# A change to a kernel

A Trainium2 kernel in Tile. Each change is traced through the code before it is run; then its result is given, and at the end why.

## The inputs

From the reference program:

~~~python
D_MODEL = 1024
BATCH = 1
SEQ = 1024
DEPTH = 1
PLE_DIM = 256
D_FF = 2816
EPS = 1e-6
GLA_HEADS = 4
GLA_DK = 128
GLA_DV = 256
GLA_LOWRANK = 16
GLA_TAU = 16.0
GLA_CHUNK = 64
DSA_HEADS = 8
DSA_LATENT = 128
IDX_HEADS = 8
IDX_DIM = 64
TOPK_MAX = 256
Q_BLOCK = 128
REL_BUCKETS = 32
REL_MAX_DIST = 128
IN_SIZES = (
    GLA_HEADS * GLA_DK,
    GLA_HEADS * GLA_DK,
    GLA_HEADS * GLA_DV,
    GLA_HEADS * GLA_DV,
    GLA_LOWRANK,
    DSA_HEADS * DSA_LATENT,
    DSA_LATENT,
    IDX_HEADS * IDX_DIM,
    IDX_DIM,
    IDX_HEADS,
    2 * D_MODEL,
)
D_IN = sum(IN_SIZES)
kernel_name = "gla_dsa_parallel_hybrid_macaron"
_drawn_inputs = setup_inputs
def setup_inputs(seed: int = 0) -> dict:
    key = jax.random.key(seed)
    ks = jax.random.split(key, 24)
    L, D, F = DEPTH, D_MODEL, D_FF
    def dense(k, shape, fan_in):
        return jax.random.normal(k, shape, jnp.float32) * (fan_in ** -0.5)
    def gain(k, shape):
        return 1.0 + 0.05 * jax.random.normal(k, shape, jnp.float32)
    return {
        "x": jax.random.normal(ks[0], (BATCH, SEQ, D), jnp.float32),
        "p": jax.random.normal(ks[1], (DEPTH, BATCH, SEQ, PLE_DIM), jnp.float32),
        "ffn1_norm": gain(ks[2], (L, D)),
        "ffn1_w_in": dense(ks[3], (L, D, 2 * F), D),
        "ffn1_w_out": dense(ks[4], (L, F, D), F),
        "mix_norm": gain(ks[5], (L, D)),
        "mix_w_in": dense(ks[6], (L, D, D_IN), D),
        "gla_alpha_w": dense(ks[7], (L, GLA_LOWRANK, GLA_HEADS * GLA_DK), GLA_LOWRANK),
        "gla_alpha_b": 0.1 * jax.random.normal(ks[8], (L, GLA_HEADS * GLA_DK), jnp.float32),
        "gla_out_norm": gain(ks[9], (L, GLA_HEADS * GLA_DV)),
        "gla_w_out": dense(ks[10], (L, GLA_HEADS * GLA_DV, D), GLA_HEADS * GLA_DV),
        "ckv_norm": gain(ks[11], (L, DSA_LATENT)),
        "dsa_w_out": dense(ks[12], (L, DSA_HEADS * DSA_LATENT, D), DSA_HEADS * DSA_LATENT),
        "rel_bias": 0.5 * jax.random.normal(ks[13], (REL_BUCKETS, DSA_HEADS), jnp.float32),
        "mix_w_out": dense(ks[14], (L, D, D), D),
        "ffn2_norm": gain(ks[15], (L, D)),
        "ffn2_w_in": dense(ks[16], (L, D, 2 * F), D),
        "ffn2_w_out": dense(ks[17], (L, F, D), F),
        "ple_norm": gain(ks[18], (L, D)),
        "ple_w_gate": dense(ks[19], (L, D, D), D),
        "ple_w_proj": dense(ks[20], (L, PLE_DIM, D), PLE_DIM),
        "final_norm": gain(ks[21], (D,)),
    }
def setup_inputs(seed=0):
    import zlib
    import numpy as np
    out = dict(_drawn_inputs(seed))
    spreads = {}
    factors = {'gla_alpha_b': 4.714,
     'gla_out_norm': 11.206,
     'ckv_norm': 8.0,
     'ffn2_norm': 3.299,
     'ple_norm': 55.328}
    for name, (base, spread) in spreads.items():
        noise = np.random.default_rng([zlib.crc32(name.encode()), seed]).standard_normal(out[name].shape)
        drawn = base * np.exp(spread * noise) if base else spread * noise
        out[name] = __import__('jax').numpy.asarray(drawn.astype(out[name].dtype))
    for name, factor in factors.items():
        out[name] = (out[name] * factor).astype(out[name].dtype)
    return out
~~~

## The kernel

This version passes the check below. Parts that the changes do not touch are left out, as marked.

~~~python
import math
from contextlib import ExitStack
import numpy as np
import concourse.bass as bass
import concourse.tile as tile
from concourse import mybir
F32 = mybir.dt.float32
FR = mybir.dt.float32r
U8 = mybir.dt.uint8
I32 = mybir.dt.int32
AF = mybir.ActivationFunctionType
ALU = mybir.AluOpType
AX = mybir.AxisListType
NOSYNC = mybir.DependencyInfo(mybir.DependencyClass.NoSync, mybir.DependencyReason.DATA)
PSUM = bass.MemoryType.PSUM
DRAM = bass.MemoryType.DRAM
P = 128
T = 1024
KD = 8
NF = 22
KP = KD // 2
FP = NF // 2
ROLE = (0, 2, 1, 3)
SETS = [(ROLE[r], list(range(r))) for r in (1, 2, 3)]
SETS += [(ROLE[k % 4], list(range(k, k + 4))) for k in range(FP - 4)]
SETS += [(ROLE[k % 4], list(range(k, FP))) for k in (FP - 3, FP - 1, FP - 2, FP - 4)]
EARLY = 3
TURN = [(i + 3) % FP for i in range(FP)]
PLAIN = 3
EPS = 1e-6
TOPK_PACE = 8.4
FILL_EARLY = 0
AFTER = 3
H = 4
LEVELS = (1, 2, 4, 8, 16, 32, 64)
AH = 8
SCALE = 128.0 ** -0.5
LOW31 = 2 ** 31 - 1
TINY = 2.0 ** -126
SIGNED = 6
TOPK_ROUND = 5.0
FUTURE = -2.0e38
NEG = -1.0e30
SEVEN = (1, 6, 7, 5, 4, 2, 3)
BLOCK = {1: 0, 2: 1, 4: 2, 5: 3, 6: 4, 7: 5, 3: 6}
G1, GM, G2, GP, GF, GO = (8 * i for i in range(6))
GAB, GCK, NG = 48, 52, 53
MISC, IQ, DKV, GQ, GK, GV, DQ, GR, GT = 0, 1, 5, 6, 10, 14, 22, 30, 38
def F(ap):
    return ap.bitcast(F32)
class Layer:
    def __init__(self, tc, a):
        self.tc, self.nc, self.a = tc, tc.nc, a
        self.pe = None
        self.te, self.ve, self.ac, self.pl = (_InOrder(tc, getattr(tc.nc, e)) for e in ("tensor", "vector", "scalar", "gpsimd"))
    def pool(self, name, bufs=1, side=None, space=None):
        kw = {}
        if space is not None:
            kw["space"] = space
        if space is not DRAM:
            kw["reuse_waits"] = "tile"
        if side is not None:
            kw["side"] = side
        cm = self.tc.tile_pool(name=name, bufs=bufs, **kw)
        return cm
    def unit(self, pool, tag, name, dtype=F32, bufs=None, shape=(P, T)):
        kw = {} if bufs is None else {"bufs": bufs}
        return pool.tile(list(shape), dtype, tag=tag, name=name, **kw)
    def banks(self, **tags):
        if self.pe is not None:
            self.pe.close()
        self.pe = ExitStack()
        self.pp = self.pe.enter_context(self.pool("ps" + "".join(tags), space=PSUM))
        self.tags = tags
        self.turn = {"d": 0, "s": 0}
    def psum(self, shape, dtype, tag=None, name=None):
        if tag in self.tags:
            return self.pp.tile(shape, dtype, tag=tag, name=name, bufs=self.tags[tag])
        more = {"d": "e", "s": "t"}[tag]
        own = {"d": 2, "s": 1}[tag]
        n = own + self.tags.get(more, 0)
        i = self.turn[tag]
        self.turn[tag] = (i + 1) % n
        if i < own:
            return self.pg.tile(shape, dtype, tag=tag, name=name, bufs=own)
        return self.pp.tile(shape, dtype, tag=more, name=name, bufs=self.tags[more])
    def weight(self, src, kt, small=None, ac=None, eng=None):
        nc = self.nc
        def tile_(tag, dtype):
            if small is not None:
                return small.tile([P, kt * P], dtype, tag="m", name=tag)
            return self.wp.tile([P, kt * P], dtype, tag=tag, name=tag, bufs=2)
# ... lines 93 to 95 left out
        wl = tile_("wl", FR)
        (ac or nc.scalar).activation(wh, raw, AF.Copy)
        (eng or self.weng).tensor_tensor(wl, raw, F(wh), op=ALU.subtract)
        return wh, wl
    def dense(self, src, kt, xs, w=None, halves=(0, 1), te=None, mid=None):
        te = te or self.nc.tensor
        wh, wl = w or self.weight(src, kt)
        ps = {h: self.psum([P, 512], F32, tag="d", name="pd") for h in halves}
        for k in range(kt):
            xh, xl = xs[k]
            ks = slice(k * P, (k + 1) * P)
            for w, moving in ((wh, (xh, xl)), (wl, (xh,))):
                for h in halves:
                    hs = slice(h * 512, h * 512 + 512)
                    for x in moving:
                        te.matmul(ps[h], w[:, ks], x[:, hs],
                                         start=(k == 0 and w is wh and x is xh),
                                         stop=(k == kt - 1 and w is wl))
            if mid is not None and k == kt - 3:
                next(mid, None)
        return [(slice(h * 512, h * 512 + 512), ps[h]) for h in halves]
    def split(self, src, pool, tag, gain=None, ac=None, eng=None):
        ac, eng = ac or self.nc.scalar, eng or self.nc.vector
        xh = pool.tile([P, T], FR, tag=tag, name="xh")
        xl = pool.tile([P, T], FR, tag=tag, name="xl")
        if gain is None:
            ac.activation(xh, src, AF.Copy)
            eng.tensor_tensor(xl, src, F(xh), op=ALU.subtract)
        else:
            g = self.gains[:, gain:gain + 1]
            ac.activation(xh, src, AF.Copy, scale=g)
            eng.scalar_tensor_tensor(xl, src, g, F(xh), op0=ALU.mult, op1=ALU.subtract)
        return xh, xl
    def rfactor(self, ss, n, out, direct=True, c0=0, c1=8):
        for _ in self.rsteps(ss, n, out, self.nc.tensor, direct, c0, c1):
            pass
    def rsteps(self, ss, n, out, te, direct=True, c0=0, c1=8):
        nc = self.nc
        nb = c1 - c0
        r = self.rp.tile([P, 8], F32, tag="r8", name="r8", bufs=2)[:, :nb]
        for a in range(c0, c1, 4):
            pt = self.psum([P, 4, P], F32, tag="s", name="pstat")
            for c in range(4):
                te.transpose(pt[:, c, :], ss[:, (a + c) * P:(a + c + 1) * P], self.ident)
            nc.vector.tensor_reduce(r[:, a - c0:a - c0 + 4], pt, axis=AX.X, op=ALU.add)
        nc.vector.tensor_scalar(r, r, 1.0 / n, EPS, op0=ALU.mult, op1=ALU.add)
        nc.gpsimd.tensor_tensor(r, r, self.mhalf[:, :nb], op=ALU.pow)
        if direct:
            dg = ss[:, c0 * P:c1 * P]
            nc.vector.tensor_tensor(dg.rearrange("p (c t) -> p c t", c=nb),
                                    self.ident[:, None, :].broadcast_to([P, nb, P]),
                                    r[:, :, None].broadcast_to([P, nb, P]), op=ALU.mult)
            yield
            for a in range(0, nb * P, 512):
                ps = self.psum([P, 512], F32, tag="s", name="pr")
                te.matmul(ps, self.ones, dg[:, a:a + 512], start=True, stop=True)
                nc.scalar.activation(out[:, c0 * P + a:c0 * P + a + 512], ps, AF.Copy)
            return
        pt = self.psum([P, 512], F32, tag="s", name="pr")
        te.transpose(pt[:nb, :P], r, self.ident)
        rt = self.rp.tile([P, P], F32, tag="rt", name="rt", bufs=1)
        nc.vector.tensor_copy(rt[:nb, :], pt[:nb, :P])
        row = self.dr.tile([nb, P], F32, name="d_r")
# ... lines 159 to 161 left out
    def sums7(self, src, plain):
        nc = self.nc
        raw = self.wp.tile([P, 8, P], F32, tag="wr", name="wr", bufs=2)
        nc.sync.dma_start(raw[:, :4, :].rearrange("p a b -> p (a b)"), src)
        if not plain:
            a21, a11, a12, a22, s1, s2, s3, s4 = (raw[:, i, :] for i in range(8))
            add, sub = ALU.add, ALU.subtract
            for o, x, y, op in ((s1, a21, a22, add), (s2, s1, a11, sub), (s3, a11, a21, sub), (s4, a12, s2, sub)):
                self.pl.tensor_tensor(o, x, y, op=op)
        return raw, slice(0, 4) if plain else slice(1, 8)
    def split7(self, raw, use):
        nc = self.nc
        n = use.stop - use.start
        wh = self.wp.tile([P, n, P], FR, tag="wh", name="wh", bufs=2)
        wl = self.wp.tile([P, n, P], FR, tag="wl", name="wl", bufs=2)
        self.ac.activation(wh, raw[:, use, :], AF.Copy)
        self.ve.tensor_tensor(wl, raw[:, use, :], F(wh), op=ALU.subtract)
        return wh, wl
    def seven(self, w, xs, ps, first, last):
        wh, wl = w
        for p in SEVEN:
            i, x = BLOCK[p], xs[p]
            for ww, half in ((wh, 0), (wh, 1), (wl, 0)):
                self.te.matmul(ps[p], ww[:, i, :], x[:, half * 512:half * 512 + 512],
                                      start=first and ww is wh and half == 0, stop=last and ww is wl)
    def begin(self, steps):
        raws = [self.sums7(*steps[i]) for i in range(2)]
        ready = [self.split7(*r) for r in raws]
        return [self.sums7(*steps[2])], ready
    def part(self, src, pool, tag, eng, ac=None):
        o = pool.tile([P, T], FR, tag=tag, name="xo")
        (ac or self.ac).activation(o[:, :512], src, AF.Copy)
        eng.tensor_tensor(o[:, 512:], src, F(o[:, :512]), op=ALU.subtract)
        return o
    def diffs(self, pool, b1, b2, *eng):
        lo, hi = slice(0, 512), slice(512, 1024)
        t1, t2, t3, t4 = (pool.tile([P, 512], F32, tag="m", name="m") for _ in range(4))
        for e, o, x, y in zip(eng, (t1, t3, t2, t4), (b1[:, hi], b2[:, hi], b2[:, hi], b2[:, lo]),
                              (b1[:, lo], b1[:, hi], t1, t2)):
            e.tensor_tensor(o, x, y, op=ALU.subtract)
        return t1, t2, t3, t4
    def load(self, pool, src, *tiles):
        b = []
        for j in tiles:
            t = pool.tile([P, T], F32, tag="t", name="b")
            self.nc.sync.dma_start(t, src[j])
            b.append(t)
        return b
    def combine(self, ps, pool):
        m1, u2, u3 = (pool.tile([P, 512], F32, tag="m", name="m") for _ in range(3))
        self.ac.activation(m1, ps[1], AF.Copy)
        self.ve.tensor_tensor(u2, m1, ps[6], op=ALU.add)
        self.ve.tensor_tensor(u3, u2, ps[7], op=ALU.add)
        return m1, u2, u3
    def outputs(self, ps, pool, g, u):
        lo, hi = slice(0, 512), slice(512, 1024)
        m1, u2, u3 = self.combine(ps, pool)
        for o, x, p in ((u[:, hi], u3, 5), (g[:, hi], u2, 5), (u[:, lo], u3, 4), (g[:, lo], m1, 2),
                        (g[:, hi], g[:, hi], 3)):
            self.ve.tensor_tensor(o, x, ps[p], op=ALU.add)
    def ffn(self, hs, xs, R, w_in, w_out, gain, gain2, d, pool, xa, follow):
        nc = self.nc
        hid = d["hid"]
        R, rs = R
# ... lines 226 to 229 left out
        self.first, follow = [], list(follow)
        xin, ops, made = {}, {}, []
        def ahead():
            ready.append(self.split7(*raws.pop(0)))
            if steps[self.at:]:
                raws.append(self.sums7(*steps[self.at]))
                self.at += 1
        def m():
            return pool.tile([P, 512], F32, tag="m", name="m")
        def sums(b1, b2, eng):
            return self.diffs(pool, b1, b2, self.ve, self.pl, eng, self.pl)
        def load(src, *tiles):
            return self.load(pool, src, *tiles)
        def early(kp):
            b = []
            for j in (2 * kp, 2 * kp + 1):
                t = pool.tile([P, T], F32, tag="t", name="xs")
                self.ve.scalar_tensor_tensor(t, hs[j], self.gains[:, gain + j:gain + j + 1], R,
                                               op0=ALU.mult, op1=ALU.mult)
                nc.sync.dma_start(d["xn"][j], t)
                b.append(t)
            t1, t2, t3, t4 = sums(*b, self.pl)
            nc.sync.dma_start(d["t4"][kp], t4)
            yield
            xin[kp] = {p: self.part(t, pool, "xb", self.ve) for p, t in ((6, t2), (7, t3), (5, t1))}
        def late(kp):
            b1, b2 = load(d["xn"], 2 * kp, 2 * kp + 1)
            t4 = m()
            nc.sync.dma_start(t4, d["t4"][kp])
            for p, t in ((1, b1[:, lo]), (4, t4), (2, b2[:, lo]), (3, b2[:, hi])):
                xin[kp][p] = self.part(t, xa, "x", self.pl if p > 3 else self.ve)
        def parts(i, *todo):
            for p, t in todo:
                ops.setdefault(i, {})[p] = self.part(t, *((xa, "x") if p < 5 else (pool, "xb")), self.ve)
# ... lines 264 to 288 left out
        def banks(keys):
            return {p: self.psum([P, 512], F32, tag="d", name="pd") for p in keys}
        for f in range(NF):
            for kp in range(KP):
# ... lines 293 to 314 left out
                if kp == KP - 1:
                    g = pool.tile([P, T], F32, tag="t", name="g")
                    u = pool.tile([P, T], F32, tag="t", name="u")
# ... lines 318 to 374 left out
    def norm(self, hs, xs_pool, gain, tpool, ordered):
        nc = self.nc
        ve, ac, pl = (self.ve, self.ac, self.pl) if ordered else (nc.vector, nc.scalar, nc.gpsimd)
        xs = []
        parts = [self.unit(self.rp, "ss", "ss", bufs=1), self.unit(tpool, "t", "ss")]
        R = self.unit(self.rp, "R", "R", bufs=1)
        def take(j):
            xs.append(self.split(hs[j], xs_pool, "x", gain + j, ac, ve))
            ss = parts[j % 2]
            if j < 2:
                ac.activation(ss, hs[j], AF.Square)
            else:
                sq = self.unit(tpool, "t", "sq")
                ac.activation(sq, hs[j], AF.Square)
                (ve if j % 2 or j > 3 else pl).tensor_tensor(ss, ss, sq, op=ALU.add)
            if j == KD - 1:
                ve.tensor_tensor(parts[0], parts[0], parts[1], op=ALU.add)
        return xs, take, R, self.rsteps(parts[0], T, R, self.te)
    def run(self):
# ... lines 394 to 401 left out
        for nm, n in (("h", 8), ("q", 4), ("k", 4), ("v", 8), ("sgr", 8), ("dq", 8), ("gate", 16),
                      ("og", 8), ("od", 8), ("hid", NF), ("xn", KD)):
            d[nm] = [dr.tile([P, T], F32, name=f"d_{nm}{i}") for i in range(n)]
        d["t4"] = [dr.tile([P, 512], F32, name=f"d_t4{i}") for i in range(KP)]
        d["ts"] = [dr.tile([P, T], F32, name=f"d_ts{i}") for i in range(2 * EARLY)]
        d["dkv"] = dr.tile([P, T], F32, name="d_dkv")
        d["bias"] = dr.tile([P, AH, 256], F32, name="d_bias")
        d["rel"] = dr.tile([AH, 384], F32, name="d_rel")
# ... lines 410 to 416 left out
        self.gains = cp.tile([P, NG], F32, name="gains")
        nc.sync.dma_start(self.gains, a["gains"])
        self.first, self.at = self.begin([(a["w1i"][0, kp], True) for kp in range(3)]), 3
        hs = []
        for j in range(KD):
            hj = self.unit(fp, f"h{j}", f"h{j}")
            nc.sync.dma_start(hj, a["xT"][j])
            hs.append(hj)
        self.ident = cp.tile([P, P], F32, name="ident")
        nc.sync.dma_start(self.ident, a["consts"][:, 0:128])
        self.ones = cp.tile([P, P], F32, name="ones")
        nc.vector.memset(self.ones, 1.0)
        self.mhalf = cp.tile([P, 8], F32, name="mhalf")
        nc.vector.memset(self.mhalf, -0.5)
        xs, take, R, rs = self.norm(hs, xp, G1, fp, False)
        for j in range(KD):
            take(j)
        xs, R, rs = self.ffn(hs, xs, (R, rs), a["w1i"], a["w1o"], G1, GM, d, fp, xp, (a["wm"][MISC], a["wm"][IQ]))
        for j in range(KD):
            nc.sync.dma_start(d["h"][j], hs[j])
        ef.close()
        self.banks(e=2, t=3)
        ek = ExitStack()
        mk = ek.enter_context(self.pool("mk"))
        em = ExitStack()
        mv = em.enter_context(self.pool("mv", side="right"))
        self.mixer_in(xs, (R, rs), d, mk, mv)
        self.banks(qk=3, pv=1, t=1)
        ea = ExitStack()
        at = ea.enter_context(self.pool("at"))
        gates = [(GT + i, d["gate"][i], AF.Sigmoid) for i in range(16)]
        self.weave(self.latent(d, mk, at), self.project(gates[:16 - AFTER], xs, R, mv, te=self.te),
                   16 - AFTER, 36 * AH // 2, FILL_EARLY)
        ea.close()
        ek.close()
        ey = ExitStack()
        yp = ey.enter_context(self.pool("y", bufs=16))
        hp = ey.enter_context(self.pool("h2"))
        og, first = self.linear_parts(d, yp, hp)
        self.te.last = self.mark
        for _ in self.project(gates[16 - AFTER:], xs, R, mv, te=self.te):
            pass
        em.close()
        ex.close()
        self.banks(e=5)
        self.weng = nc.vector
        ef = ExitStack()
        fp = _Tagged(ef.enter_context(self.pool("f2")), {"xb": 12, "t": 4, "m": 7})
        hs, xs, R, rs = self.mixer_out(d, og, first, yp, hp, fp)
        xs, R, rs = self.ffn(hs, xs, (R, rs), a["w2i"], a["w2o"], G2, GP, d, fp, yp, (a["wpg"][0], a["wpg"][1]))
        pxs = []
        for j in range(2):
            pj = self.unit(fp, "t", "pj")
            nc.sync.dma_start(pj, a["pT"][j])
            pxs.append(self.split(pj, fp, "xb"))
        ss = self.unit(fp, "xb", "ss")
        Rf = self.unit(fp, "xb", "Rf")
        for half in range(2):
            cs = slice(half * 512, half * 512 + 512)
            def pair(n, **kw):
                (_, pg), = self.dense(a["wpg"][n], KD, xs, halves=(half,), **kw)
                (_, pp), = self.dense(None, 2, pxs, w=self.weight(a["wpp"][n], 2, fp), halves=(half,))
                return pp, pg
            done = []
            if half == 0:
                done = [pair(0, te=self.te, w=self.first.pop(0))]
                next(rs)
                done.append(pair(1, te=self.te, w=self.first.pop(0), mid=rs))
            for n in range(KD):
                pp, pg = done.pop(0) if done else pair(n)
                t = self.unit(fp, "t", "t1")
                g, y = t[:, :512], t[:, 512:]
# ... lines 489 to 498 left out
            self.rfactor(ss, T, Rf, c0=4 * half, c1=4 * half + 4)
            for n in range(KD):
                h = hs[n][:, cs]
                nc.vector.scalar_tensor_tensor(h, h, self.gains[:, GF + n:GF + n + 1], Rf[:, cs],
                                               op0=ALU.mult, op1=ALU.mult)
                nc.sync.dma_start(a["out"][n][:, cs], h)
        ef.close()
        ey.close()
        ew.close()
        self.pe.close()
        es.close()
    def weave(self, first, second, n, price, early):
        done, marks, self.mark = 0.0, [], None
        for got in first:
            done += got
            while len(marks) < n and done >= price * len(marks) / n - early:
                marks.append(self.mark)
        for mark in marks:
            self.te.last = mark
            next(second)
    def mixer_in(self, xs, R, d, mk, mv):
        nc, a = self.nc, self.a
        wm = a["wm"]
        R, rs = R
        cm = mk.tile([P, P], F32, name="cm")
        nc.sync.dma_start(cm, a["consts"][:, 256:384])
        self.m1 = mk.tile([P, 256], F32, name="m1")
        nc.sync.dma_start(self.m1, a["consts"][:, 384:640])
        eg = ExitStack()
        mi = eg.enter_context(self.pool("mi"))
        ei = ExitStack()
        mx = ei.enter_context(self.pool("mx"))
        def proj(i, **kw):
            return self.dense(wm[i], KD, xs, **kw)
        first = [proj(MISC, te=self.te, w=self.first.pop(0))]
        next(rs)
        first.append(proj(IQ, te=self.te, w=self.first.pop(0), mid=rs))
        self.weng = nc.gpsimd
        self.misc = misc = mi.tile([P, T], F32, name="misc")
        for hs, pm in first[0]:
            nc.vector.tensor_tensor(misc[:, hs], pm, R[:, hs], op=ALU.mult)
        zero = mv.tile([P, T], F32, tag="ev", name="zero", bufs=2)
        nc.vector.memset(zero, 0.0)
        kst = mx.tile([P, T], FR, name="kst")
        kz0 = mx.tile([P, T], FR, name="kz0")
        kz1 = mx.tile([P, T], FR, name="kz1")
        klo = mx.tile([P, T], FR, tag="rl", name="klo", bufs=2)
        lo, hi = slice(0, 64), slice(64, 128)
        nc.scalar.activation(kst[lo], misc[lo], AF.Copy)
        nc.scalar.activation(kz0[lo], misc[lo], AF.Copy)
        nc.scalar.activation(kz0[hi], zero[hi], AF.Copy)
        nc.scalar.activation(kz1[lo], zero[lo], AF.Copy)
        nc.vector.tensor_tensor(klo[lo], misc[lo], F(kst[lo]), op=ALU.subtract)
        nc.sync.dma_start(F(kst[hi]), F(klo[lo]))
        nc.sync.dma_start(F(kz1[hi]), F(kz0[lo]))
        iw = mx.tile([P, 8, 8], F32, name="iw")
        sc = [None, None] + [mk.tile([P, (b + 1) * P], F32, name=f"sc{b}") for b in range(2, 8)]
        self.sc = sc
        def index_query(n):
            q = mv.tile([P, T], F32, tag="ev", name="iq", bufs=2)
            for hs, pq in proj(IQ + n) if n else first[1]:
                nc.vector.tensor_tensor(q[:, hs], pq, R[:, hs], op=ALU.mult)
            qh = [mx.tile([P, T], FR, tag="qh", name="qh", bufs=4) for _ in range(2)]
            ql = mx.tile([P, T], FR, tag="ql", name="ql", bufs=2)
            nc.scalar.activation(qh[0][lo], q[lo], AF.Copy)
            nc.scalar.activation(qh[1][hi], q[hi], AF.Copy)
            nc.vector.tensor_tensor(ql[lo], q[lo], F(qh[0][lo]), op=ALU.subtract)
            nc.vector.tensor_tensor(ql[hi], q[hi], F(qh[1][hi]), op=ALU.subtract)
            nc.sync.dma_start(F(qh[0][hi]), F(qh[0][lo]))
            nc.sync.dma_start(F(qh[1][lo]), F(qh[1][hi]))
            return qh, ql
        def index_score(n, qh, ql):
            for b in range(2, 8):
                nk = (b + 1) * P
                bs = slice(b * P, (b + 1) * P)
                for i in range(2):
                    h = 2 * n + i
                    cols = [(c, min(c + 512, nk)) for c in range(0, nk, 512)]
                    if b == 4:
                        cols = [(0, 384), (384, 640)]
                    pss = [self.psum([P, 512], F32, tag="s", name="psc") for _ in cols]
                    for (c0, c1), ps in zip(cols, pss):
                        nc.tensor.matmul(ps[:, :c1 - c0], qh[i][:, bs], kst[:, c0:c1], start=True, stop=False)
                    for (c0, c1), ps in zip(cols, pss):
                        nc.tensor.matmul(ps[:, :c1 - c0], ql[:, bs], (kz0, kz1)[i][:, c0:c1], start=False, stop=True)
                    r = mx.tile([P, T], F32, tag="rl", name="relu", bufs=2)
                    for (c0, c1), ps in zip(cols, pss):
                        nc.scalar.activation(r[:, c0:c1], ps[:, :c1 - c0], AF.Relu)
                    w = iw[:, b, h:h + 1]
                    if h == 0:
                        nc.vector.tensor_scalar(sc[b], r[:, :nk], w, None, op0=ALU.mult)
                    else:
                        nc.vector.scalar_tensor_tensor(sc[b], r[:, :nk], w, sc[b], op0=ALU.mult, op1=ALU.add)
        iq = [index_query(0)]
        for g in range(2):
            pt = self.psum([P, 4, P], F32, tag="s", name="ptr")
            for c in range(4):
                b = g * 4 + c
                nc.tensor.transpose(pt[:, c, :], misc[:, b * P:(b + 1) * P], self.ident)
            nc.vector.tensor_scalar(iw[:, g * 4:g * 4 + 4, :], pt[:, :, 96:104], 8.0 ** -0.5, 64.0 ** -0.5,
                                    op0=ALU.mult, op1=ALU.mult)
        for n in range(1, 4):
            iq.append(index_query(n))
            index_score(n - 1, *iq[n - 1])
        dkv = mv.tile([P, T], F32, tag="ev", name="dkv", bufs=2)
# ... lines 604 to 607 left out
        ei.close()
        rounds = self.topk(sc, cm, mv)
        todo = []
        for h in range(H):
# ... lines 612 to 617 left out
        spent = 0.0
        for t, _ in enumerate(self.project(todo, xs, R, mv)):
            while spent < TOPK_PACE * (t + 1):
                got = next(rounds, None)
                if got is None:
                    break
                spent += got
            if t < 24 and t % 6 == 5:
                while next(gla):
                    pass
        for _ in rounds:
            pass
        eg.close()
    def topk(self, sc, cm, mv):
# ... lines 632 to 634 left out
        def small(name, dtype=F32):
            return mv.tile([P, 6], dtype, name=f"k_{name}")
# ... lines 637 to 639 left out
        junk = [mv.tile([P, T], U8, name=f"k_junk{i}") for i in range(2)]
# ... lines 641 to 661 left out
        def update(bit, signed):
            c = slice(SIGNED - 2, 6) if signed else slice(0, SIGNED - 2)
            ve.tensor_tensor(t[:, c], s[:, c], thr[:, c], op=ALU.is_ge)
            ve.tensor_scalar(inc[:, c], t[:, c], -2.0 ** 31 if bit == 31 else 2.0 ** bit, None, op0=ALU.mult)
            ve.tensor_tensor(key[:, c], key[:, c], inc[:, c], op=ALU.bitwise_or)
            if bit == 31:
                ve.tensor_scalar(flip[:, c], key[:, c], 31, None, op0=ALU.arith_shift_right)
                ve.tensor_scalar(flip[:, c], flip[:, c], LOW31, None, op0=ALU.bitwise_xor)
                ve.tensor_scalar(flip[:, c], flip[:, c], LOW31 if signed else -2 ** 31, None,
                                 op0=ALU.bitwise_and if signed else ALU.bitwise_or)
# ... lines 672 to 707 left out
        for b in bl:
            n, c = (b + 1) * P, slice(b - 2, b - 1)
            le = junk[:, :n]
            eq, cum = (mv.tile([P, T], F32, tag="ev", name=nm, bufs=2)[:, :n] for nm in ("eq", "cum"))
# ... lines 712 to 719 left out
    def project(self, todo, xs, R, mv, te=None):
        nc = self.nc
        for w, dst, kind in todo:
            z = mv.tile([P, T], F32, tag="ev", name="z", bufs=2)
            for hs, pz in self.dense(self.a["wm"][w], KD, xs, te=te):
                nc.scalar.activation(z[:, hs], pz, AF.Copy, scale=SCALE if kind == "q" else 1.0)
            nc.gpsimd.tensor_tensor(z, z, R, op=ALU.mult)
            if kind is not None and kind != "q":
                nc.scalar.activation(z, z, kind)
            nc.sync.dma_start(dst, z)
            yield 10.4
    def gla(self, d, gp):
        nc, a = self.nc, self.a
        c8 = "p (c t) -> p c t"
        lm = gp.tile([P, len(LEVELS), 64], U8, name="lm")
        lf = gp.tile([P, len(LEVELS) * 64], F32, tag="A", name="lf", bufs=1)
        nc.sync.dma_start(lf, a["consts"][:, 1024:])
        nc.vector.tensor_copy(lm, lf.rearrange("p (l t) -> p l t", t=64))
        aw = gp.tile([P, H * P], F32, name="aw")
        nc.sync.dma_start(aw, a["alpha_w"])
        BUFS = {"e": 3, "X": 2, "o": 2}
        def u(tag, shape=(P, T), dtype=F32):
            return gp.tile(list(shape), dtype, tag=tag, name=f"g_{tag}", bufs=BUFS.get(tag, 1))
        def quarters(n=P):
            for g in range(2):
                yield slice(g * 4, g * 4 + 4), self.psum([P, 4, n], F32, tag="s", name="pq"), range(4 * g, 4 * g + 4)
        for h in range(H):
# ... lines 747 to 764 left out
            V = u("V", shape=(P, 8, 256))
# ... lines 766 to 773 left out
            A = u("A", shape=(P, 8, P))
# ... lines 775 to 780 left out
            for li, m in enumerate(LEVELS):
                nn = T // (2 * m)
                v3 = lambda t: t.rearrange("p (n j) -> p n j", j=2 * m)
                E, X = u("e"), u("X")
# ... lines 785 to 803 left out
            dec = gp.tile([P, 8], F32, tag="dec", name="dec", bufs=2)
# ... lines 805 to 814 left out
            for gs, pt, cc in quarters():
                for i, c in enumerate(cc):
                    nc.tensor.transpose(pt[:, i, :], k[:, c * P:(c + 1) * P], self.ident)
                nc.scalar.activation(kt[:, gs, :], pt, AF.Copy)
            yield 0.9
            S = u("S", shape=(P, 8, 256))
            for c in range(7):
                pu = self.psum([P, 512], F32, tag="s", name="pu")
                nc.tensor.matmul(pu[:, :256], kt[:, c, :], V[:, c, :], start=True, stop=True)
                if c == 0:
                    nc.vector.tensor_copy(S[:, 1, :], pu[:, :256])
                else:
                    nc.vector.scalar_tensor_tensor(S[:, c + 1, :], S[:, c, :], dec[:, c:c + 1], pu[:, :256],
                                                   op0=ALU.mult, op1=ALU.add)
            yield 3.0
            sq = [u("ss"), u("e")]
            os = []
            for half in range(2):
                es = slice(half * P, (half + 1) * P)
                o = u("o", shape=(P, 8, P))
                for gs, po, cc in quarters():
                    for i, c in enumerate(cc):
                        cs = slice(c * P, (c + 1) * P)
                        nc.tensor.matmul(po[:, i, :], V[:, c, es], A[:, c, :], start=True, stop=(c == 0))
                        if c:
                            nc.tensor.matmul(po[:, i, :], S[:, c, es], q[:, cs], start=False, stop=True)
                    nc.scalar.activation(o[:, gs, :], po, AF.Copy)
                o = o.rearrange("p c t -> p (c t)")
                nc.scalar.activation(sq[half], o, AF.Square)
                if half:
                    nc.gpsimd.tensor_tensor(sq[0], sq[0], sq[1], op=ALU.add)
                os.append(o)
                yield 3.4
            Ro = u("X")
            self.rfactor(sq[0], 2 * P, Ro, direct=False)
            for half in range(2):
                j = 2 * h + half
                o = os[half]
                sg = u("vt")
                nc.sync.dma_start(sg, d["sgr"][j])
                nc.vector.scalar_tensor_tensor(o, o, self.gains[:, GO + j:GO + j + 1], Ro,
                                               op0=ALU.mult, op1=ALU.mult)
                nc.gpsimd.tensor_tensor(o, o, sg, op=ALU.mult)
                nc.sync.dma_start(d["og"][j], o)
            yield 0
    def latent(self, d, mk, at):
        nc, a = self.nc, self.a
        BUFS = {"l": 5, "pt": 4, "q": 4, "ct": 2}
        def u(tag, shape=(P, T), dtype=F32):
            return at.tile(list(shape), dtype, tag=tag, name=f"a_{tag}", bufs=BUFS.get(tag, 1))
        rel = u("l")
        nc.sync.dma_start(rel[:, :P], a["rel"])
        oh = u("l")
        nc.sync.dma_start(oh[:, :384], a["consts"][:, 640:1024])
        J = u("l")[:, :P]
        nc.sync.dma_start(J, a["consts"][:, 128:256])
        pr = self.psum([P, 512], F32, tag="s", name="pr")
        nc.tensor.matmul(pr[:, :384], rel[:, :P], oh[:, :384], start=True, stop=True)
        rv = u("l")
        nc.vector.tensor_copy(rv[:, :384], pr[:, :384])
        nc.sync.dma_start(d["rel"], rv[:AH, :384])
        X = u("pt", shape=(P, 4, 256))
        X2 = u("pt", shape=(P, 4, 256))
        dd = d["rel"][:, :]
        for g, x in enumerate((X, X2)):
            nc.sync.dma_start(x, bass.AP(dd.tensor, dd.offset + g * 4 * 384, [[1, P], [384, 4], [1, 256]]))
        bs = [u("l", shape=(P, 4, 256)) for _ in range(2)]
        for h in range(AH):
            pr = self.psum([P, 512], F32, tag="s", name="pr")
            nc.tensor.matmul(pr[:, :256], J, (X, X2)[h // 4][:, h % 4, :], start=True, stop=True)
            nc.scalar.activation(bs[h // 4][:, h % 4, :], pr[:, :256], AF.Copy)
        for g in range(2):
            nc.sync.dma_start(d["bias"][:, g * 4:g * 4 + 4, :], bs[g])
        yield 0
        dkv = u("l")
        nc.sync.dma_start(dkv, d["dkv"])
        ss = u("l")
        nc.scalar.activation(ss, dkv, AF.Square)
        Rc = u("l")
        self.rfactor(ss, P, Rc)
        nc.vector.scalar_tensor_tensor(dkv, dkv, self.gains[:, GCK:GCK + 1], Rc, op0=ALU.mult, op1=ALU.mult)
        cth, ctl = self.split(dkv, _Tagged(at, BUFS), "ct")
        ckh = at.tile([P, 8, P], FR, name="ckh")
        ckl = at.tile([P, 8, P], FR, name="ckl")
        for g in range(2):
            pt = self.psum([P, 4, P], F32, tag="s", name="ptc")
            for c in range(4):
                cc = g * 4 + c
                nc.tensor.transpose(pt[:, c, :], dkv[:, cc * P:(cc + 1) * P], self.ident)
            gs = slice(g * 4, g * 4 + 4)
            nc.scalar.activation(ckh[:, gs, :], pt, AF.Copy)
            nc.vector.tensor_tensor(ckl[:, gs, :], pt, F(ckh[:, gs, :]), op=ALU.subtract)
        yield 0
        for pair in range(AH // 2):
            qs = []
            bias = at.tile([P, 2, 256], F32, tag="bias", name="bias", bufs=2)
            nc.sync.dma_start(bias, d["bias"][:, 2 * pair:2 * pair + 2, :])
            for i in range(2):
                dq = u("l")
                nc.sync.dma_start(dq, d["dq"][2 * pair + i])
                qs.append(self.split(dq, _Tagged(at, BUFS), "q", eng=nc.gpsimd))
            for b in range(8):
                nk = (b + 1) * P
                bs = slice(b * P, (b + 1) * P)
                far = max(nk - 256, 0)
                ls = []
                for i in range(2):
                    h = 2 * pair + i
                    qh, ql = qs[i]
                    cols = {4: [(0, 384), (384, 640)], 5: [(0, 512), (512, 768)], 6: [(0, 512), (512, 896)],
                            7: [(0, 512), (512, 1024)]}.get(b, [(0, nk)])
                    pss = [self.psum([P, 512], F32, tag="qk", name="pqk") for _ in cols]
                    for (c0, c1), ps in zip(cols, pss):
                        nc.tensor.matmul(ps[:, :c1 - c0], qh[:, bs], cth[:, c0:c1], start=True, stop=False)
                        nc.tensor.matmul(ps[:, :c1 - c0], qh[:, bs], ctl[:, c0:c1], start=False, stop=False)
                    for (c0, c1), ps in zip(cols, pss):
                        nc.tensor.matmul(ps[:, :c1 - c0], ql[:, bs], cth[:, c0:c1], start=False, stop=True)
                    nm = at.tile([P, 256], F32, tag="nm", name="nm", bufs=4)
                    nw = nk - far
# ... lines 934 to 936 left out
                    st = at.tile([P, 6], F32, tag="st", name="st", bufs=4)
                    parts = []
                    for (c0, c1), ps in zip(cols, pss):
                        f1 = min(c1, far)
                        if c0 < f1:
                            parts.append((c0, f1, ps[:, :f1 - c0], self.sc[b][:, c0:f1]))
                        n0 = max(c0, far)
                        if n0 < c1:
                            parts.append((n0, c1, ps[:, n0 - c0:c1 - c0], nm[:, n0 - far:c1 - far]))
                    for x, (c0, c1, p_, m_) in enumerate(parts):
                        nc.vector.tensor_tensor_reduce(out=l[:, c0:c1], in0=p_, in1=m_, scale=1.0,
                                                       scalar=(-3.4e38 if x == 0 else st[:, x - 1:x]),
                                                       op0=ALU.add, op1=ALU.max, accum_out=st[:, x:x + 1])
                    x = len(parts)
                    nc.vector.tensor_scalar(st[:, 4:5], st[:, x - 1:x], -SCALE, None, op0=ALU.mult)
                    nc.scalar.activation(l[:, :nk], l[:, :nk], AF.Exp, bias=st[:, 4:5], scale=SCALE,
                                         accum_out=st[:, 5:6])
                    nc.vector.reciprocal(st[:, 5:6], st[:, 5:6])
                    if i:
                        nc.scalar.activation(l[:, :nk], l[:, :nk], AF.Copy, scale=st[:, 5:6])
                    else:
                        nc.vector.tensor_scalar(l[:, :nk], l[:, :nk], st[:, 5:6], None, op0=ALU.mult)
                    ls.append(l)
                pv = self.psum([P, 512], F32, tag="pv", name="pv")
                for s0 in range(0, b + 1, 4):
                    s1 = min(s0 + 4, b + 1)
                    ph = u("pt", shape=(P, 4, 256), dtype=FR)
                    pl = u("pt", shape=(P, 4, 256), dtype=FR)
                    for s in range(s0, s1, 2):
                        e = min(s + 2, s1) - s
                        pt = self.psum([P, 2, 2, P], F32, tag="s", name="ptp")
                        for x in range(e):
                            for i in range(2):
                                nc.tensor.transpose(pt[:, x, i, :], ls[i][:, (s + x) * P:(s + x + 1) * P], self.ident)
                        src = pt[:, :e].rearrange("p a b c -> p a (b c)")
                        xs = slice(s - s0, s - s0 + e)
                        nc.scalar.activation(ph[:, xs, :], src, AF.Copy)
                        nc.vector.tensor_tensor(pl[:, xs, :], src, F(ph[:, xs, :]), op=ALU.subtract)
                    for s in range(s0, s1):
                        x = s - s0
                        nc.tensor.matmul(pv[:, :256], ckh[:, s, :], ph[:, x, :], start=(s == 0), stop=False)
                        nc.tensor.matmul(pv[:, :256], ckh[:, s, :], pl[:, x, :], start=False, stop=False)
                        ins = nc.tensor.matmul(pv[:, :256], ckl[:, s, :], ph[:, x, :], start=False, stop=(s == b))
                o = at.tile([P, 256], F32, tag="o", name="o", bufs=2)
                nc.scalar.activation(o, pv[:, :256], AF.Copy)
                for i in range(2):
                    nc.sync.dma_start(d["od"][2 * pair + i][:, bs], o[:, i * P:(i + 1) * P])
                self.mark = ins.ins.name
                yield b + 1
    def linear_parts(self, d, yp, hp):
        og = [hp.tile([P, T], F32, tag=f"h{j}", name="og") for j in range(KD)]
        for j in range(KD):
            self.nc.sync.dma_start(og[j], d["og"][j])
        lo, hi = slice(0, 512), slice(512, 1024)
        first = [{0: self.part(og[2 * kp][:, hi], yp, "x", self.ve)} for kp in range(KP)]
        for kp in range(KP):
            b1, b2 = og[2 * kp:2 * kp + 2]
            for p, t in ((1, b1[:, lo]), (2, b2[:, lo]), (3, b2[:, hi])):
                first[kp][p] = self.part(t, yp, "x", self.ve)
        return og, first
    def mixer_out(self, d, og, xin, yp, hp, fp):
        nc, a = self.nc, self.a
        lo, hi = slice(0, 512), slice(512, 1024)
        steps = [(a["wx"][n, kp], n == 0) for n in range(3 * KP) for kp in range(KP)]
        steps += [(a["w2i"][0, kp], True) for kp in range(3)]
        raws, ready = self.begin(steps)
        at = 3
        ys, hs, loads = [], [], {}
        def feed(kp, b):
            t1, t2, t3, t4 = self.diffs(fp, *b, self.ve, self.pl, self.ve, self.pl)
            new = [(1, b[0][:, lo]), (6, t2), (7, t3), (5, t1), (4, t4), (2, b[1][:, lo]), (3, b[1][:, hi])]
            return {p: self.part(t, *((yp, "x") if p < 5 else (fp, "xb")), self.ve) for p, t in new}
        for s in range(3 * KP * KP):
            q, n, kp = s // (KP * KP), s // KP % KP, s % KP
            if kp == 0:
                if s == KP:
                    self.turn["d"] = 0
                ps = {p: self.psum([P, 512], F32, tag="d", name="pd")
                      for p in ([(x, h) for x in range(2) for h in range(2)] if s == 0 else SEVEN)}
                if q < 2:
                    gates = []
                    for x in range(2):
                        g = self.unit(self.rp, ("ss", "R")[x], "gate", bufs=1)
                        nc.sync.dma_start(g, d["gate"][8 * q + 2 * n + x])
                        gates.append(g)
                if n == 0 and q:
                    xin = nxt
                if n == KP - 1:
                    nxt = []
            w = ready.pop(0)
            if s < KP:
                for i in range(2):
# ... lines 1029 to 1038 left out
            if kp == KP - 1:
                if q == 0:
                    out = [hp.tile([P, T], F32, tag=f"h{2 * n + x}", name="y") for x in range(2)]
                    ys += out
                elif q == 1:
                    out = [fp.tile([P, T], F32, tag="t", name="z") for x in range(2)]
# ... lines 1045 to 1086 left out
            if q == 2 and n == 0 and kp == 1:
                for t in range(KD):
                    hs.append(hp.tile([P, T], F32, tag=f"h{t}", name="h"))
# ... lines 1090 to 1095 left out
        self.first, self.at = (raws, ready), 3
        return hs, xs, R, rs
class _InOrder:
    def __init__(self, tc, eng):
        self.tc, self.eng, self.last = tc, eng, None
    def __getattr__(self, name):
        def call(*args, **kw):
            ins = getattr(self.eng, name)(*args, **kw)
            if self.last is not None:
                self.tc.add_manual_dep(ins.ins, self.last, NOSYNC, reason="program order")
            self.last = ins.ins.name
            return ins
        return call
class _Tagged:
    def __init__(self, pool, bufs):
        self.p, self.b = pool, bufs
    def tile(self, shape, dtype, tag=None, name=None, bufs=None):
        return self.p.tile(shape, dtype, tag=tag, name=name, bufs=bufs or self.b.get(tag, 1))
def _bucket(dist):
    d = np.maximum(dist, 0)
    ratio = np.maximum(d, 1).astype(np.float32) / np.float32(16)
    large = 16 + (np.log(ratio) / np.float32(math.log(8.0)) * np.float32(16)).astype(np.int32)
    return np.where(d < 16, d, np.minimum(large, 31))
# ... lines 1119 to 1134 left out
def _tiles(w, n):
    kt = w.shape[0] // P
    return np.ascontiguousarray(w.reshape(kt, P, n, P).transpose(2, 1, 0, 3).reshape(n, P, kt * P))
def _blocks(w, kp, n, pairs):
    w = w.reshape(kp, 2, P, 2, n, P) if pairs == "far" else w.reshape(kp, 2, P, n, 2, P).transpose(0, 1, 2, 4, 3, 5)
    w = w.transpose(4, 0, 2, 3, 1, 5)
    w = np.stack([w[:, :, :, 1, 0], w[:, :, :, 0, 0], w[:, :, :, 0, 1], w[:, :, :, 1, 1]], axis=3)
    return np.ascontiguousarray(w).reshape(n, kp, P, 4 * P)
def _cols(v):
    return v.reshape(-1, P).T
# ... lines 1145 to 1154 left out
    gq, gk, gv, gr, ga, dq, dkv, iq, ik, iw, gates = np.split(w, np.cumsum(sizes)[:-1].tolist(), axis=-1)
# ... lines 1156 to 1161 left out
    rel = np.zeros((P, P), np.float32)
# ... lines 1163 to 1173 left out
def kernel(**inputs):
# ... lines 1175 to 1178 left out
    aps = {n: nc.dram_tensor(n, v.shape, mybir.dt.from_np(v.dtype), kind="ExternalInput").ap()
           for n, v in arrays.items()}
    aps["out"] = nc.dram_tensor("out", (KD, P, T), F32, kind="ExternalOutput").ap()
# ... lines 1182 to 1187 left out
~~~

## The check

Each version is built for the chip and then run in the instruction-level simulator with its race detector on. The run must end, and the outputs must be finite and agree with the reference within bounds. A version can fail by a data race, a semaphore race, a deadlock, NaN or inf, wrong values, a read of memory that it has not written, or a refusal by the build. The simulator fills memory that was never written with NaN and refuses most reads of bytes that still belong to an earlier tile. Tile gives a tile its slot at its first write; tiles of one tag take their slots in the order in which the code first writes them, while other ready work may be reordered; a deadlock over slots is found when the kernel is built. The race detector takes semaphore waits and drains, with what follows from them, as order. Queue order serves between TensorE's matmuls and transposes, except in the row-tile case below; on another engine it does not order a compute instruction's write after an earlier compute instruction's read, whatever the distance. It also counts as data races, when nothing orders them, two engines on one PSUM bank and 32-partition quadrant, reads included; two matmuls from different row tiles of one tiling mode into one bank and quadrant; and two Pool instructions in which different Q7 cores both read or both write the same 16 partitions, the cores being counted from each operand's start partition. A wait on an engine's compute instruction covers its earlier compute instructions. Most reads of SBUF or PSUM bytes last written under another tensor's name are refused, padding included.

## Change 1, to the kernel above

~~~diff
--- before.py
+++ after.py
@@ -29,7 +29,7 @@
 PLAIN = 3
 EPS = 1e-6
 TOPK_PACE = 8.4
-FILL_EARLY = 0
+LEAD = 3
 AFTER = 3
 H = 4
 LEVELS = (1, 2, 4, 8, 16, 32, 64)
@@ -445,8 +445,8 @@
         ea = ExitStack()
         at = ea.enter_context(self.pool("at"))
         gates = [(GT + i, d["gate"][i], AF.Sigmoid) for i in range(16)]
-        self.weave(self.latent(d, mk, at), self.project(gates[:16 - AFTER], xs, R, mv, te=self.te),
-                   16 - AFTER, 36 * AH // 2, FILL_EARLY)
+        self.weave(self.latent(d, at), self.project(gates[:16 - AFTER], xs, R, mv, te=self.te),
+                   [max(0, i - LEAD + 0.5) * 36 * AH // 2 / (16 - AFTER - LEAD) for i in range(16 - AFTER)])
         ea.close()
         ek.close()
         ey = ExitStack()
@@ -507,14 +507,14 @@
         ew.close()
         self.pe.close()
         es.close()
-    def weave(self, first, second, n, price, early):
+    def weave(self, first, second, starts):
         done, marks, self.mark = 0.0, [], None
         for got in first:
+            while len(marks) < len(starts) and done >= starts[len(marks)]:
+                marks.append(self.mark)
             done += got
-            while len(marks) < n and done >= price * len(marks) / n - early:
-                marks.append(self.mark)
         for mark in marks:
-            self.te.last = mark
+            self.te.last = mark or self.te.last
             next(second)
     def mixer_in(self, xs, R, d, mk, mv):
         nc, a = self.nc, self.a
@@ -589,6 +589,7 @@
                         nc.vector.tensor_scalar(sc[b], r[:, :nk], w, None, op0=ALU.mult)
                     else:
                         nc.vector.scalar_tensor_tensor(sc[b], r[:, :nk], w, sc[b], op0=ALU.mult, op1=ALU.add)
+        self.near_bias(d, mx)
         iq = [index_query(0)]
         for g in range(2):
             pt = self.psum([P, 4, P], F32, tag="s", name="ptr")
@@ -857,35 +858,34 @@
                 nc.gpsimd.tensor_tensor(o, o, sg, op=ALU.mult)
                 nc.sync.dma_start(d["og"][j], o)
             yield 0
-    def latent(self, d, mk, at):
+    def near_bias(self, d, pool):
+        nc, a = self.nc, self.a
+        def u(shape=(P, T)):
+            return pool.tile(list(shape), F32, tag="bias", name="bias", bufs=3)
+        rel = u()
+        J, rel, oh = rel[:, :P], rel[:, P:2 * P], rel[:, 2 * P:2 * P + 384]
+        nc.sync.dma_start(J, a["consts"][:, 128:256])
+        nc.sync.dma_start(rel, a["rel"])
+        nc.sync.dma_start(oh, a["consts"][:, 640:1024])
+        pr = self.psum([P, 512], F32, tag="s", name="pr")
+        nc.tensor.matmul(pr[:, :384], rel, oh, start=True, stop=True)
+        rv = u()
+        nc.vector.tensor_copy(rv[:, :384], pr[:, :384])
+        nc.sync.dma_start(d["rel"], rv[:AH, :384])
+        dd = d["rel"][:, :]
+        for g in range(2):
+            x = u((P, 4, 256))
+            nc.sync.dma_start(x, bass.AP(dd.tensor, dd.offset + g * 4 * 384, [[1, P], [384, 4], [1, 256]]))
+            for h in range(4):
+                pr = self.psum([P, 512], F32, tag="s", name="pr")
+                nc.tensor.matmul(pr[:, :256], J, x[:, h, :], start=True, stop=True)
+                nc.scalar.activation(x[:, h, :], pr[:, :256], AF.Copy)
+            nc.sync.dma_start(d["bias"][:, g * 4:g * 4 + 4, :], x)
+    def latent(self, d, at):
         nc, a = self.nc, self.a
         BUFS = {"l": 5, "pt": 4, "q": 4, "ct": 2}
         def u(tag, shape=(P, T), dtype=F32):
             return at.tile(list(shape), dtype, tag=tag, name=f"a_{tag}", bufs=BUFS.get(tag, 1))
-        rel = u("l")
-        nc.sync.dma_start(rel[:, :P], a["rel"])
-        oh = u("l")
-        nc.sync.dma_start(oh[:, :384], a["consts"][:, 640:1024])
-        J = u("l")[:, :P]
-        nc.sync.dma_start(J, a["consts"][:, 128:256])
-        pr = self.psum([P, 512], F32, tag="s", name="pr")
-        nc.tensor.matmul(pr[:, :384], rel[:, :P], oh[:, :384], start=True, stop=True)
-        rv = u("l")
-        nc.vector.tensor_copy(rv[:, :384], pr[:, :384])
-        nc.sync.dma_start(d["rel"], rv[:AH, :384])
-        X = u("pt", shape=(P, 4, 256))
-        X2 = u("pt", shape=(P, 4, 256))
-        dd = d["rel"][:, :]
-        for g, x in enumerate((X, X2)):
-            nc.sync.dma_start(x, bass.AP(dd.tensor, dd.offset + g * 4 * 384, [[1, P], [384, 4], [1, 256]]))
-        bs = [u("l", shape=(P, 4, 256)) for _ in range(2)]
-        for h in range(AH):
-            pr = self.psum([P, 512], F32, tag="s", name="pr")
-            nc.tensor.matmul(pr[:, :256], J, (X, X2)[h // 4][:, h % 4, :], start=True, stop=True)
-            nc.scalar.activation(bs[h // 4][:, h % 4, :], pr[:, :256], AF.Copy)
-        for g in range(2):
-            nc.sync.dma_start(d["bias"][:, g * 4:g * 4 + 4, :], bs[g])
-        yield 0
         dkv = u("l")
         nc.sync.dma_start(dkv, d["dkv"])
         ss = u("l")
~~~

### Trace

**Step 1. Hunks in order.**
- Constants: `FILL_EARLY` goes and `LEAD = 3` comes.
- `run`: `latent` loses its `mk` argument, and `weave` gets a list of 13 start values in place of a count, a price and an offset.
- `weave`: the threshold test now comes before `done += got`, and `mark or self.te.last` replaces `mark`.
- `mixer_in`: `self.near_bias(d, mx)` is called before `iq = [index_query(0)]`.
- `near_bias` is new. It uses tag `bias` in pool `mx`, 3 slots of 4096 bytes per partition, PSUM tag `s`, and DRAM tiles `d["rel"]` and `d["bias"]`.
- `latent`: the bias block and its `yield 0` are removed. Tags `l` and `pt` in `at` lose those tiles.

**Step 2. near_bias, operands and writers.** The first tile is cut into J = columns 0:128, rel = 128:256 and oh = 256:640. Each is written by its own DMA before `nc.tensor.matmul(pr[:, :384], rel, oh, ...)`. Both matmul operands start at partition 0, and the output is 384 fp32 columns, under the 512 of one bank. `rv[:AH, :384]` is written by `tensor_copy`, then sent to `d["rel"]`, which has shape [8, 384]. The hand-built pattern reads up to offset 127 + 3·384 + 255 = 1534 within a group of 4·384 = 1536 elements, so it stays inside. These are legal reads of written bytes.

**Step 3. In-place overwrite of x.** Could `nc.scalar.activation(x[:, h, :], pr[:, :256], AF.Copy)` overwrite columns that a later matmul needs? Matmul h reads only `x[:, h, :]`, and the activation for h consumes that matmul's PSUM result. The next matmul reads columns (h+1)·256 onward. The dependency through `pr` orders the overwrite after the read. For h = 0, 1 and 3 the ranges 0:256, 256:512 and 768:1024 are disjoint. The output DMA depends on all four writes.

**Step 4. Slots of tag `bias`.** First writes come in the order J/rel/oh tile, rv, x(g=0), x(g=1). With 3 slots, under a fixed rotation the fourth would take the first tile's slot, where J lives. J is still read by the g=1 matmuls: `nc.tensor.matmul(pr[:, :256], J, x[:, h, :], ...)`. So does x(g=1) have to wait for J's tile? It needs one free slot, and rv is released once the DMA to `d["rel"]` completes. The g=0 load already depends on that DMA through `d["rel"]`. If slots are taken from whichever tile has been released, rv's slot serves x(g=1) with no cycle. The tile description speaks of allocation from a free pool, not of fixed rotation, so the free slot of rv closes this. J's tile holding one of three slots leaves two, enough for rv/x(0) and x(1).

**Step 5. PSUM during near_bias.** `self.banks(e=2, t=3)` is in force, so tag `s` has 1 + 3 = 4 tiles by turn. Nine more requests shift the turn by 1. Each `pr` is read at once by VectorE or ScalarE, and nothing holds one across another. The later `cols` requests take at most 2 together, so any phase of the turn serves.

**Step 6. Space in `mx`.** The growth is 12 KiB. The printed tags of `mx` (three K tiles 12 KiB, `rl` 8, `qh` 16, `ql` 8, `iw` 0.25) become about 56 KiB. With x operands 64, `mk` about 18, misc 4, `ev` 8, weights about 24 and `rp` about 9, the printed sum is near 184 KiB of about 208. The full total cannot be formed because lines of `run`, `mixer_in` and `topk` are left out. No overflow shows.

**Step 7. Readers of `d["bias"]`.** `latent` reads `d["bias"][:, 2 * pair:2 * pair + 2, :]` for pairs 0 to 3, heads 0 to 7. `near_bias` writes heads 0:4 and 4:8. All are written under the same DRAM tile name in earlier code. The removed `mk` is not used in the printed body of `latent`; three lines there are left out.

**Step 8. mark None.** The first yield of `latent` is now the `yield 0` after `ckl`, with `self.mark = None`. `self.te.last = mark or self.te.last` keeps the former link, so early projections chain after an older TensorE instruction. That instruction precedes them in code, so no backward edge is added.

**Step 9. The number of marks.** The start expression is evaluated left to right as `max(0, i - 2.5) * 36 * 8 // 2 / 10`.
- i = 0, 1, 2: 0.
- i = 3: 0.5·288 = 144, //2 = 72, /10 = 7.2.
- i = 7: 4.5·288 = 1296, 648, 64.8.
- i = 11: 8.5·288 = 2448, 1224, 122.4.
- i = 12: 9.5·288 = 2736, 1368, 136.8.

`latent` yields 0, then 1 to 8 for each of four pairs, total 4·36 = 144. The test uses `done` before the addition.
- First yield: done = 0, three marks are appended.
- Pair 0: the values before each addition are 0, 1, 3, 6, 10, 15, 21, 28. At 10 the 7.2 mark is taken; at 28 the 21.6 mark is taken.
- Pair 3 starts at 108: the values are 108, 109, 111, 114, 118, 123, 129, 136. At 109, i = 10 (108.0) is certainly met (met already at 108). At 123, i = 11 (122.4) is met.
- Last yield: done = 136, and 136 >= 136.8 is false. Then `done += got` gives 144 and the loop ends with no further test.

So `marks` has 12 entries, not 13. The old code tested after the addition with its last threshold 144·12/13 = 132.9, which gave 13.

**Step 10. What the missing mark costs.** `for mark in marks: ... next(second)` advances `project(gates[:13])` twelve times. Each `next` runs one body up to `yield 10.4`, so gates 0 to 11 are stored. Nothing drains `second`. The later call `self.project(gates[16 - AFTER:], ...)` covers gates 13, 14 and 15. Does anything else write `d["gate"][12]`? The printed code writes gate tiles only through these lists.

**Step 11. The reader.** `mixer_out` runs `nc.sync.dma_start(g, d["gate"][8 * q + 2 * n + x])` for q < 2. At q = 1, n = 2, x = 0 the index is 12. That DMA reads a [128, 1024] DRAM tile that no instruction has written. The rest of the gate arithmetic is in left-out lines, but the read itself is printed and unconditional.

**Step 12. Weighing.** `near_bias` holds: its riskiest access, the in-place write of x, is closed by the dependency through `pr`. The certain fault on every schedule is the thirteenth gate projection, lost because the final threshold 136.8 exceeds 136. The first symptom should be the read of the never-written gate tile 12. If that were not refused as such, NaN would follow, or the builder might object to a tile with no writer; both are less likely names for the same fault. The forecast is a read of memory never written.

Verdict before the run: it reads memory that it has not written, or goes out of bounds (chance of passing: 3 in 100).

### Result

The version produced NaN or inf.

~~~text
NonfiniteError: d_gate12_115 has 131072 nan elements, 100%
~~~

## Trying a fix

Steps 9 to 11 found this fault: `d_gate12_115` is `d["gate"][12]`, and 131072 is 128·1024, the whole tile. The thirteenth start, 136.8, is never tested after `done` becomes 144. `weave` must supply a mark for every start, the last block's for any left over.

~~~diff
--- before.py
+++ after.py
@@ -514,4 +514,5 @@
                 marks.append(self.mark)
             done += got
+        marks += [self.mark] * (len(starts) - len(marks))
         for mark in marks:
             self.te.last = mark or self.te.last
~~~

The list grows from 12 to 13 marks, so `next(second)` also runs the body for gate 12 and its DMA writes the tile. Its mark is the last matmul of `latent`, the one that the old code gave it, which precedes it in the code, so no cycle arises. It takes two `d` tiles of two, so the turn is unchanged. The build had already accepted the slots and the space. What remains is a race or a wrong value behind the NaN, which seems unlikely. Chance of passing: 91 in 100.

The patched version passed the check.

The pass confirms that the thirteenth projection was the missing one; the patched version was not run on a chip. It cures the fault, keeping the start list and `LEAD`. The forecast's "the one that the old code gave it" is false: the old code's last threshold, about 132.9, was already met at 136, so its mark was that of block b = 6 of the last pair. Gate 12 now follows the block b = 7, inside which 136.8 falls.

## Why change 1 failed

The deciding rule is the code's own arithmetic: work handed out by thresholds runs only for thresholds that some test meets, and nothing drains `second`. Before the change the test followed the addition, with a last threshold of 144·12/13, about 132.9, so all 13 projections ran.

A chip would be harmed too, since gate 12 would be loaded from DRAM that the program never filled.

The trace in hindsight. The forecast was right that the version fails and at which tile, but it put the failure down as a read of memory never written, and the result was NaN or inf. Step 9 decided it, with steps 10 and 11 carrying the missing mark to gate tile 12; recounted, 136 against 136.8 and 12 marks of 13 hold. Step 12 had named NaN as the less likely outcome of the same fault. The other numbers hold on recount: 1534 in step 2, a turn shifted by 1 in step 5, 132.9 in step 9. Step 4 rested on slots coming from a free pool and step 6 on an incomplete total. The failing version was built and ran until NaN was found, and the patched version passed with `near_bias` unchanged, so no slot deadlock or overflow of space stopped either.

To carry over. When a loop that hands out work by cost thresholds has its test moved before the accumulation, compare the last threshold with the total less the last cost, and check whether anything drains the remaining work.
